# A change to a kernel

A Trainium2 kernel in Tile. Each change is traced through the code before it is run; then its result is given, and at the end why.

## The inputs

From the reference program:

~~~python
D_MODEL = 1024
BATCH = 1
SEQ = 1024
DEPTH = 2
GRID_W = 64
CTX_LEN = 256
N_ATT_HEADS = 4
ATT_HEAD_DIM = 64
ATT_V_DIM = 2 * ATT_HEAD_DIM
QK_WIDTH = N_ATT_HEADS * 2 * ATT_HEAD_DIM
ATT_WIDTH = N_ATT_HEADS * ATT_V_DIM
CONV_WIDTH = D_MODEL // 4
CONV_WIDTH_K = 3
FOURIER_WIDTH = D_MODEL // 4
FOURIER_GROUPS = 4
FOURIER_GROUP_DIM = FOURIER_WIDTH // FOURIER_GROUPS
MIX_WIDTH = ATT_WIDTH + CONV_WIDTH + FOURIER_WIDTH
IN_WIDTH = 2 * QK_WIDTH + ATT_WIDTH + 3 * CONV_WIDTH + FOURIER_WIDTH
SPLITS = (QK_WIDTH, 2 * QK_WIDTH, 2 * QK_WIDTH + ATT_WIDTH,
          2 * QK_WIDTH + ATT_WIDTH + CONV_WIDTH,
          2 * QK_WIDTH + ATT_WIDTH + 2 * CONV_WIDTH,
          2 * QK_WIDTH + ATT_WIDTH + 3 * CONV_WIDTH)
D_FF = 4 * D_MODEL
Q_BLOCK = 128
ROPE_BASE = 10000.0
LN_EPS = 1e-5
RMS_EPS = 1e-5
DEEPNORM_ALPHA = (2 * DEPTH) ** 0.25
DEEPNORM_BETA = (8 * DEPTH) ** -0.25
kernel_name = "hymba_diffattn_conv_fnet_deepnorm_trunk"
def setup_inputs(seed: int = 0) -> dict:
    key = jax.random.key(seed)
    ks = jax.random.split(key, 20)
    f32 = jnp.float32
    D = D_MODEL
    x = jax.random.normal(ks[0], (BATCH, SEQ, D), f32)
    c = jax.random.normal(ks[1], (BATCH, D), f32)
    ctx = jax.random.normal(ks[2], (BATCH, CTX_LEN, D), f32)
    c_ctx = jax.random.normal(ks[3], (D,), f32)
    w_mod = jax.random.normal(ks[4], (DEPTH, D, 6 * D), f32) * D ** -0.5
    b_mod = jax.random.normal(ks[5], (DEPTH, 6 * D), f32) * 0.02
    col_scale = jnp.ones((IN_WIDTH,), f32).at[2 * QK_WIDTH:2 * QK_WIDTH + ATT_WIDTH].set(DEEPNORM_BETA)
    w_in = jax.random.normal(ks[6], (DEPTH, D, IN_WIDTH), f32) * D ** -0.5 * col_scale
    diff_lambda = jax.random.normal(ks[7], (DEPTH, 4, ATT_HEAD_DIM), f32) * 0.1
    subln_w = 1.0 + 0.02 * jax.random.normal(ks[8], (DEPTH, ATT_V_DIM), f32)
    conv_w = jax.random.normal(ks[9], (DEPTH, CONV_WIDTH_K, CONV_WIDTH), f32) * CONV_WIDTH_K ** -0.5
    conv_b = jax.random.normal(ks[10], (DEPTH, CONV_WIDTH), f32) * 0.02
    w_out = jax.random.normal(ks[11], (DEPTH, MIX_WIDTH, D), f32) * MIX_WIDTH ** -0.5 * DEEPNORM_BETA
    ln1_g = 1.0 + 0.02 * jax.random.normal(ks[12], (DEPTH, D), f32)
    ln1_b = 0.02 * jax.random.normal(ks[13], (DEPTH, D), f32)
    w_up = jax.random.normal(ks[14], (DEPTH, D, D_FF), f32) * D ** -0.5 * DEEPNORM_BETA
    w_down = jax.random.normal(ks[15], (DEPTH, D_FF, D), f32) * D_FF ** -0.5 * DEEPNORM_BETA
    ln2_g = 1.0 + 0.02 * jax.random.normal(ks[16], (DEPTH, D), f32)
    ln2_b = 0.02 * jax.random.normal(ks[17], (DEPTH, D), f32)
    return {"x": x, "c": c, "ctx": ctx, "c_ctx": c_ctx, "w_mod": w_mod, "b_mod": b_mod,
            "w_in": w_in, "diff_lambda": diff_lambda, "subln_w": subln_w, "conv_w": conv_w,
            "conv_b": conv_b, "w_out": w_out, "ln1_g": ln1_g, "ln1_b": ln1_b, "w_up": w_up,
            "w_down": w_down, "ln2_g": ln2_g, "ln2_b": ln2_b}
def setup_inputs(seed=0):
    import zlib
    import numpy as np
    out = dict(_drawn_inputs(seed))
    spreads = {}
    factors = {'b_mod': 2.808, 'diff_lambda': 3.539, 'subln_w': 8.0, 'conv_b': 8.0}
    for name, (base, spread) in spreads.items():
        noise = np.random.default_rng([zlib.crc32(name.encode()), seed]).standard_normal(out[name].shape)
        drawn = base * np.exp(spread * noise) if base else spread * noise
        out[name] = __import__('jax').numpy.asarray(drawn.astype(out[name].dtype))
    for name, factor in factors.items():
        out[name] = (out[name] * factor).astype(out[name].dtype)
    return out
~~~

## The kernel

This version passes the check below. Parts that the changes do not touch are left out, as marked.

~~~python
import math
import numpy as np
import concourse.bacc as bacc
import concourse.bass as bass
import concourse.tile as tile
from concourse import mybir
from concourse.bass_utils import run_bass_kernel_spmd
F32 = mybir.dt.float32
F32R = mybir.dt.float32r
AF = mybir.ActivationFunctionType
ALU = mybir.AluOpType
AX = mybir.AxisListType
PSUM = bass.MemoryType.PSUM
DRAM = bass.MemoryType.DRAM
D = 1024
SEQ = 1024
CTX = 256
TOK = SEQ + CTX
DEPTH = 2
NH = 4
FF = 4096
KT = D // 128
NFF = FF // 128
ALPHA = (2 * DEPTH) ** 0.25
SCALE = 64 ** -0.5
LN_EPS = 1e-5
# ... lines 27 to 48 left out
FL = 2
# ... lines 50 to 69 left out
NPL = 2
# ... lines 71 to 77 left out
    wm = a["w_mod"]
# ... lines 79 to 102 left out
    half = 32
# ... lines 104 to 133 left out
class Prog:
# ... lines 135 to 141 left out
        self.wsrc, self.wrdy, self.wraw = [], [], []
# ... lines 143 to 151 left out
    def s5(self, dt=F32, shape=(128, 1280)):
        return self.sp.tile(list(shape), dt, tag="s5", bufs=self.N5, name=self.nm("a"))
    def s4(self, dt=F32, shape=(128, 1024)):
        return self.s4p.tile(list(shape), dt, tag="s4", bufs=self.N4, name=self.nm("b"))
    def t5(self, dt=F32, shape=(128, 1280)):
        return self.s4p.tile(list(shape), dt, tag="t5", bufs=12, name=self.nm("t"))
    def mw(self):
        return self.s4p.tile([128, 2, 256], F32, tag="mw", bufs=2, name=self.nm("w"))
# ... lines 160 to 173 left out
    def sm(self, shape, dt=F32, bufs=4, tag=None):
        tag = tag or "sm" + "x".join(map(str, shape))
        return self.cp.tile(list(shape), dt, tag=tag, bufs=bufs, name=self.nm("c"))
    def cst(self, shape, dt=F32):
        n = self.nm("k")
        return self.cp.tile(list(shape), dt, tag=n, bufs=1, name=n)
    def p3(self):
        t = self.pp.tile([128, 3, 512], F32, tag="p3", bufs=2, name=self.nm("p"))
        return t.rearrange("p a b -> p (a b)")
    def p2(self):
        return self.pp.tile([128, 2, 512], F32, tag="p2", bufs=4, name=self.nm("q"))
    def p1(self):
        return self.pp.tile([128, 512], F32, tag="p1", bufs=self.NP1, name=self.nm("q"))
    def dr(self, shape, dt=F32):
        n = self.nm("d")
        return self.dp.tile(list(shape), dt, tag=n, bufs=1, name=n)
    def load(self, dst, src):
        if dst.dtype == F32R:
            dst = dst.bitcast(F32)
        self.last_load = self.nc.sync.dma_start(dst, src).ins
# ... lines 194 to 197 left out
    def lo(self, out, x, hi, eng=None):
        (eng or self.nc.vector).tensor_tensor(out, x, hi, op=ALU.subtract)
    def mm3(self, out, lh, ll, rh, rl, start, stop, on=False):
        mm = self.nc.tensor.matmul
        mm(out, lh, rh, start=start, stop=False, skip_group_check=on)
        mm(out, lh, rl, start=False, stop=False, skip_group_check=on)
        mm(out, ll, rh, start=False, stop=stop, skip_group_check=on)
# ... lines 205 to 231 left out
        self.mhalf = self.cst([128, 10])
        nc.vector.memset(self.mhalf, -0.5)
        self.sT = self.cst([128, KT, 2])
        nc.scalar.activation(self.sT, c, AF.Exp, scale=-1.0)
# ... lines 236 to 244 left out
        self.grow = {}
# ... lines 246 to 261 left out
        sm = self.cst([128, 2, 2])
        nc.vector.reduce_sum(sm, pr, axis=AX.X)
# ... lines 264 to 275 left out
        acc = {}
        def job(q, kt):
            cs = slice(256 * q, 256 * q + 256)
            def load():
                w = self.mw()
                with self.tc.issue_after(self.anchor):
                    self.load(w, self.a["wmr"][idx, :, kt:kt + 2, cs])
                return w
# ... lines 284 to 307 left out
        for load, run in self.mod_jobs(idx):
# ... lines 309 to 318 left out
        for i, (_, run) in enumerate(jobs):
# ... lines 320 to 327 left out
        ps = self.tailp()
# ... lines 329 to 349 left out
    def fold(self, l, which, lc, ch, vecs):
        nc = self.nc
        A = self.sm([128, 2, KT], bufs=4, tag="fold")
# ... lines 353 to 358 left out
    def first_xmod(self):
        nc = self.nc
        X, raw, wm, pm, rs = [], {}, {}, {}, {}
# ... lines 362 to 414 left out
        PS = [[(s0, a[:, 0:512]), (s1, a[:, 512:1024])],
# ... lines 416 to 418 left out
        W = []
# ... lines 420 to 454 left out
        raw = self.s4(F32, shape)
        self.load(raw, src)
        hi = self.s4(F32R, shape)
        lo = (los or self.s4)(F32R, shape)
# ... lines 459 to 461 left out
    def pre(self, X, groups, per, ahead=0):
        ws = [self.wget() for _ in range(2)]
        self.wq_fill(ahead)
        ps = [None, None]
# ... lines 466 to 480 left out
        wh, wl = self.wrdy.pop(0)
        ps = self.p3()
# ... lines 483 to 508 left out
        hi, lo = self.hl_out.pop(0)
# ... lines 510 to 515 left out
        hi, lo = self.s5(F32R), self.s5(F32R)
# ... lines 517 to 521 left out
    def vproj(self, X, l, pair):
# ... lines 523 to 525 left out
        for t in range(TOK // 128):
            ps = self.p1()
            sl = slice(128 * t, 128 * t + 128)
            for kt in range(KT):
                xh, xl = X[kt]
                wh, wl = w[kt // 4]
# ... lines 532 to 567 left out
    def fourier1(self, f, n):
# ... lines 569 to 573 left out
        R = self.s5(F32, [128, 10, 128])
# ... lines 575 to 597 left out
        hi = self.s5(F32R, [128, 10, 128])
        lo = self.s5(F32R, [128, 10, 128])
# ... lines 600 to 629 left out
    def fourier2(self, b, n):
        nc = self.nc
        P = n // 256
# ... lines 633 to 638 left out
        hi, lo = self.comps[b]
# ... lines 640 to 651 left out
        def s2(k):
# ... lines 653 to 655 left out
            for i in range(2):
                r = 2 * k + i
                sl = slice(128 * r, 128 * r + 128)
# ... lines 659 to 700 left out
    def in_proj(self, X, l, PS=None):
        with self.tc.manual_schedule():
            self.in_steps(X, l, PS)
    def in_steps(self, X, l, PS):
# ... lines 705 to 720 left out
        def tail():
# ... lines 722 to 822 left out
        for _ in bg:
# ... lines 824 to 839 left out
    def head_load(self, h, l):
# ... lines 841 to 843 left out
        Q, K = [], []
# ... lines 845 to 856 left out
    def att_S(self, h, qb, keys, p):
        nc = self.nc
        Q, K = self.heads[h]
# ... lines 860 to 862 left out
        ps = self.p3()
# ... lines 864 to 870 left out
    def att_C(self, l, h, b, sums):
        nc = self.nc
        Q, K = self.heads[h]
        qs = slice(SEQ + 128 * b, SEQ + 128 * b + 128)
        ks = slice(SEQ, TOK)
        ps = self.p3()
# ... lines 877 to 883 left out
        S = [sums[:, 8 + b:9 + b], self.sm([128, 1], bufs=12)]
# ... lines 885 to 958 left out
        ps = self.p1()
# ... lines 960 to 973 left out
        for _ in range(Y2):
# ... lines 975 to 988 left out
        hi = self.s5(F32R)
        lo = self.s5(F32R)
        self.hl[h] = hi, lo
# ... lines 992 to 1001 left out
        hi, lo = self.hl[3]
# ... lines 1003 to 1017 left out
    def attention_steps(self, l):
# ... lines 1019 to 1023 left out
        st = {}
# ... lines 1025 to 1044 left out
        self.hl = {}
        O = self.out_proj_setup(l)
        v1(V1[0])
        for i in range(N + LAG + 1):
            T = []
            k = i - LAG
            if 0 <= k < N:
# ... lines 1052 to 1055 left out
                T = [self.att_T(E, Ec and Ec[0], st["aT", kh, kqb], kb, g) for g in range(3)]
# ... lines 1057 to 1062 left out
            if i < N:
# ... lines 1064 to 1068 left out
                S = [sums[:, qb + b:qb + b + 1], self.sm([128, 1], bufs=12)]
# ... lines 1070 to 1124 left out
            if 0 <= k < N:
# ... lines 1126 to 1128 left out
                elif kh and kqb == FQ[0] * 2:
                    tails.append(self.att_fin(l, kh - 1, *st["h", kh - 1]))
# ... lines 1131 to 1134 left out
        self.hl[3] = self.s5(F32R), self.s5(F32R)
        fin = self.att_last(l, *st["h", NH - 1])
        O.start2()
        for j, k in enumerate(FE[1:]):
            next(fin, None)
# ... lines 1140 to 1144 left out
        for _ in fin:
            pass
        self.mt_store(3, *self.hl[3], TOK if l == 0 else SEQ)
# ... lines 1148 to 1150 left out
        return O.finish()
    def stats(self, st):
        nc = self.nc
        mv = self.sm([128, 2], bufs=4, tag="mv")
# ... lines 1155 to 1163 stand in the diff
        self.load(t, ap.to_broadcast([128, D]))
        return t
    def to_T(self, ys, A, B, v, X, t0):
        nc = self.nc
        w = 128 * len(ys)
        keep = None
        for kp in range(KT // 2):
            if keep:
                self.nc.sync.dma_start(*keep)
            pt = self.p1()
            tmp = self.s4(F32, [128, 512])
            for k in range(2):
                kt = 2 * kp + k
                for i, y in enumerate(ys):
                    nc.tensor.transpose(pt[:, w * k + 128 * i:w * k + 128 * i + 128],
                                        y[:, 128 * kt:128 * kt + 128], self.ident)
            for k in range(2):
                kt = 2 * kp + k
                hi, lo = X[kt]
                sl = slice(t0, t0 + w)
                pk = pt[:, w * k:w * k + w]
                tk = tmp[:, w * k:w * k + w]
                nc.scalar.activation(hi[:, sl], pk, AF.Identity, bias=B[:, v, kt:kt + 1],
                                     scale=A[:, v, kt:kt + 1])
# ... lines 1188 to 1190 left out
                else:
                    nc.scalar.activation(tk, pk, AF.Identity, bias=B[:, v, kt:kt + 1],
                                         scale=A[:, v, kt:kt + 1])
# ... lines 1194 to 1200 left out
    def out_proj_setup(self, l):
        nc = self.nc
        n = TOK if l == 0 else SEQ
        T = n // 128
        W, ld, gs, X2, xr, ys, s6, P = {}, {}, {}, [], {}, {}, {}, {}
        st = {}
        self.yn = {}
        self.XF = self.dr([KT, 128, SEQ if l else TOK])
        def mload(t, parts):
            sl = slice(128 * t, 128 * t + 128)
# ... lines 1211 to 1215 left out
        def rload(t):
            if t < T:
                if t in (0, 9):
                    v = int(t > 8)
                    gs[v] = self.bcast(self.grow[(l, 2, v)], self.s5(F32, [128, D]))
                xr[t] = self.s4()
                self.load(xr[t], self.xres[t])
        def raff(t):
            if l and t < T:
                nc.gpsimd.tensor_tensor(xr[t], xr[t], st["lg"], op=ALU.mult)
                nc.gpsimd.tensor_tensor(xr[t], xr[t], st["lb"], op=ALU.add)
        def mms(t, c, kts):
# ... lines 1228 to 1233 left out
            sl = slice(128 * t, 128 * t + 128)
# ... lines 1235 to 1261 left out
        def evac(t, c):
            if c == 0:
                ys[t] = self.s4()
                s6[t] = self.sm([128, 2, 6], bufs=3)
            h = slice(c, c + 512)
            nc.vector.tensor_tensor(ys[t][:, h], P.pop((t, c)), gs[int(t >= 8)][:, h], op=ALU.mult)
# ... lines 1268 to 1291 left out
        def turn(t):
            work.append(self.to_T([ys.pop(t), ys.pop(t + 1)], *st["AB"], int(t >= 8), X2, 128 * t))
# ... lines 1294 to 1347 left out
        self.X2d = {t: self.dr([128, D]) for t in range(T)}
# ... lines 1349 to 1351 left out
            def load():
                if q not in G:
                    G[q] = [[self.ma() for _ in range(2)]
                            for _ in range(2)]
                    for i in range(2):
                        c = slice(512 * q + 256 * i, 512 * q + 256 * i + 256)
                        for j in range(2):
                            self.load(G[q][j][i], self.a["lnr"][l, j:j + 1, c].to_broadcast([128, 256]))
                w = self.mw()
                self.load(w.rearrange("p a b -> p (a b)"), self.yn[t][:, cs])
                return w
# ... lines 1363 to 1388 left out
    def mlp_blocks(self, X2, l):
        nc = self.nc
        T, HB = SEQ // 128, SEQ // 2
        NG = (NFF // 2 - NPL) // 2
        act, v, g = nc.scalar, nc.vector, nc.gpsimd
        self.gs, self.wraw = {}, []
# ... lines 1395 to 1398 left out
        def back(k=1):
# ... lines 1400 to 1413 left out
        def sum_add(k):
# ... lines 1415 to 1423 left out
        def sum_split(k):
# ... lines 1425 to 1431 left out
        def plain(f, tasks):
            wh, wl = self.wrdy.pop(0)
            ps = self.p3()
            h = 0
            for c in (0, 512):
                for k0 in (0, 4):
                    for kt in range(k0, k0 + 4):
                        xh, xl = X2[kt]
                        self.mm3(ps[:, c:c + 512], wh[:, kt], wl[:, kt], xh[:, c:c + 512], xl[:, c:c + 512],
                                 kt == 0, kt == KT - 1)
                    for q in tasks.get(h, ()):
                        q()
                    h += 1
            return plain_evac(f, ps)
        ready = self.ready
        st = [plain_evac(f, ready[f]) for f in range(2)]
# ... lines 1448 to 1452 left out
        P = lambda fn, *a: (lambda: fn(*a))
# ... lines 1454 to 1464 left out
        NP = NFF // 2
        R, F, U, W = {}, {}, {}, {}
        seq = [(NPL, 1), (NPL, 2), (NPL + 1, 1), (NPL + 1, 2)]
# ... lines 1468 to 1471 left out
        def wload(p):
            if p < NP:
                R[p] = [self.s4(F32, [128, KT, 128]) for _ in range(2)]
                for i in range(2):
                    self.load(R[p][i], self.a["wu"][l, 2 * p + i])
        def wsum(n):
# ... lines 1478 to 1494 left out
        def whi(n):
            if n < N:
                F[n] = [y[:, HB:SEQ].rearrange("p (k f) -> p k f", k=4) for y in X2[n % 4]]
                act.copy(F[n][0], W[n])
        def wlo(n):
            if n < N:
                self.lo(F[n][1], W.pop(n), F[n][0])
# ... lines 1502 to 1507 left out
        Q, H, todo = {}, {}, []
# ... lines 1509 to 1511 left out
        def evac(n):
            p, i = seq[n]
            a, b, c = Q[p]
            if i == 1:
                H[p] = [self.s5(F32, [128, 2, HB]) for _ in range(2)]
            q, r = H[p][:2]
            y = None
            if i in (1, 6):
                act.copy(q[:, int(i == 6)], a)
            elif i == 7:
                act.copy(r[:, 1], a)
                y = r[:, 1]
                return lambda: v.tensor_tensor(y, c, y, op=ALU.add), lambda: square(y)
            elif i == 2:
                y = q[:, 0]
                v.tensor_tensor(y, b, y, op=ALU.add)
            elif i == 4:
                act.activation(r[:, 0], a, AF.Relu)
                return None, lambda: act.activation(r[:, 0], r[:, 0], AF.Square)
            elif i == 3:
                y = q[:, 1]
                v.tensor_tensor(y, c, y, op=ALU.add)
                Q.pop(p)
            return None, None if y is None else (lambda: square(y))
# ... lines 1536 to 1559 left out
        down = self.down_blocks(l, NG)
# ... lines 1561 to 1588 left out
        for _ in bg:
# ... lines 1590 to 1593 left out
        for _ in down:
            pass
    def mlp_blocks0(self, X2, l):
        nc = self.nc
        n = TOK
        T, HB, Q2 = n // 128, n // 2, n // 4
        NG = (NFF // 2 - NPL) // 2
        act, v, g = nc.scalar, nc.vector, nc.gpsimd
        self.gs, self.wraw = {}, []
# ... lines 1603 to 1611 left out
        def tail():
# ... lines 1613 to 1617 left out
        def back(k=1):
# ... lines 1619 to 1632 left out
        def sum_add(k):
# ... lines 1634 to 1642 left out
        def sum_split(k):
# ... lines 1644 to 1649 left out
        WP = {}
# ... lines 1651 to 1654 left out
        def pconv(f):
# ... lines 1656 to 1658 left out
            act.copy(hi, raw)
            self.lo(lo, raw, hi)
            WP[f] = hi, lo
        def plain(f, tasks):
            wh, wl = WP.pop(f)
            ps = self.p3()
            h = 0
            for c, w in chunks(n):
                for k0 in (0, 4):
                    for kt in range(k0, k0 + 4):
                        xh, xl = X2[kt]
                        self.mm3(ps[:, c:c + w], wh[:, kt], wl[:, kt], xh[:, c:c + w], xl[:, c:c + w],
                                 kt == 0, kt == KT - 1)
                    for q in tasks.get(h, ()):
                        q()
                    h += 1
            return plain_evac(f, ps)
        B = {1: lambda k: [y[:, :HB] for y in X2[k]],
             2: lambda k: [y[:, :HB] for y in X2[k + 4]],
             3: lambda k: [y[:, HB:] for y in X2[k + 4]],
             5: lambda k: [y[:, :HB] for y in TS[k][0]],
             6: lambda k: [y[:, HB:] for y in TS[k][0]],
             7: lambda k: [y[:, :HB] for y in TS[k][1]],
# ... lines 1682 to 1691 stand in the diff
                R[p] = [self.s4(F32, [128, KT, 128]) for _ in range(2)]
                for i in range(2):
                    self.load(R[p][i], self.a["wu"][l, 2 * p + i])
        def wsum(n):
            if n >= N:
                return
            p, i = seq[n]
# ... lines 1699 to 1703 left out
            elif i == 6:
                v.tensor_tensor(U[p][:, 1], U[p][:, 0], a11, op=ALU.subtract)
            elif i == 7:
                v.tensor_tensor(a21, a11, a21, op=ALU.subtract)
            elif i == 3:
                v.tensor_tensor(a12, a12, U[p][:, 1], op=ALU.subtract)
# ... lines 1710 to 1716 stand in the diff
                self.lo(F[n][1], W.pop(n), F[n][0])
        def prod(n, o, start):
            hi, lo = F.pop(n)
            i = seq[n][1]
            for h in range(2):
                c = slice(Q2 * h, Q2 * h + Q2)
                for k in range(4):
                    xh, xl = B[i](k)
                    self.mm3(o[:, h, :Q2], hi[:, k], lo[:, k], xh[:, c], xl[:, c], start and k == 0, k == 3, not start)
        Q, H = {}, {}
# ... lines 1727 to 1730 left out
        def evac(n):
            p, i = seq[n]
            ps = Q[p][i][:, :, :Q2]
            h = H.setdefault(p, {})
            y = None
            if i == 1:
                h["q"] = self.t5(F32, [128, 2, HB])
            if i == 7:
                h["r"] = self.t5(F32, [128, 2, HB])
            if i in (1, 6):
                act.copy(two(h["q"][:, int(i == 6)]), ps)
            elif i == 7:
                y = h["r"][:, 1]
                act.copy(two(y), ps)
                c = Q[p][5][:, :, :Q2]
                return lambda: v.tensor_tensor(two(y), c, two(y), op=ALU.add), lambda: square(y)
            elif i == 2:
                y = h["q"][:, 0]
                v.tensor_tensor(two(y), ps, two(y), op=ALU.add)
            elif i == 4:
                y = h["r"][:, 0]
                act.activation(two(y), ps, AF.Relu)
                Q.pop(p)
                return None, lambda: act.activation(y, y, AF.Square)
            elif i == 3:
                y = h["q"][:, 1]
                v.tensor_tensor(two(y), ps, two(y), op=ALU.add)
            return None, None if y is None else (lambda: square(y))
        def hsums(p, k):
            h = H[p]
            q, r = h["q"], h["r"]
            if k == 0:
                h["s"], h["t"] = self.t5(F32, [128, 2, HB]), self.t5(F32, [128, 2, HB])
            s, t = h["s"], h["t"]
            o, x, y, op = ((s[:, 0], q[:, 1], r[:, 1], ALU.add), (t[:, 0], q[:, 0], q[:, 1], ALU.subtract),
                           (s[:, 1], s[:, 0], q[:, 0], ALU.subtract), (t[:, 1], r[:, 0], s[:, 1], ALU.subtract))[k]
            v.tensor_tensor(o, x, y, op=op)
        def hstore(p):
            h = H.pop(p)
            n = p - NPL
# ... lines 1771 to 1774 left out
        P = lambda fn, *a: (lambda: fn(*a))
        ready = self.ready
        praw(2)
        praw(3)
        st = [plain_evac(f, ready[f]) for f in range(2)]
        pconv(2)
        sum_load(0)
# ... lines 1782 to 1797 stand in the diff
            q = Q.setdefault(p, {})
            q[i] = q[{6: 1, 7: 1, 4: 1, 3: 5}[i]] if i in (6, 7, 4, 3) else self.p2()
            prod(k, q[i], i in (1, 2, 5))
            nxt = evac(k)
            whi(k + 3)
# ... lines 1803 to 1808 stand in the diff
            post = nxt[1]
            if k == 0:
                st[3]()
            if p > NPL and i in (5, 6):
                hsums(p - 1, 0 if i == 5 else 2)
# ... lines 1814 to 1827 stand in the diff
            while tails or self.tailq:
                tail()
# ... lines 1830 to 1836 stand in the diff
        self.sbuf(20)
        for _ in down:
            pass
    def down_blocks(self, l, NG):
        nc = self.nc
        n = SEQ if l else TOK
        T, HB, NB = n // 128, n // 2, D // 2
        act, v, g = nc.scalar, nc.vector, nc.gpsimd
        TH = T // 2
# ... lines 1846 to 1850 left out
        seq = [(n, i) for n in range(NG) for i in order]
        prods = [(n, i, t) for n in range(NG) for i, t in steps]
        acc = [None] * T
        RW, RH, FW, FH, TT = {}, {}, {}, {}, {}
        def wload(n, j, m):
            if n < NG:
                f = 2 * NPL + 4 * n
                RW[n, j, m] = (self.s4 if n or l else self.s5)(F32, [128, 2, NB])
                self.load(RW[n, j, m], self.a["wd"][l, f:f + 4].rearrange("(e j) p d -> j p e d", j=2)
                          [j][:, :, NB * m:NB * m + NB])
# ... lines 1861 to 1863 left out
        def form(n, i):
            w = lambda j, m: RW[n, j, m]
            if i == 5:
                TT[n, 1] = self.s5(F32, [128, 2, NB])
                (g if n else v).tensor_tensor(TT[n, 1], w(0, 1), w(0, 0), op=ALU.subtract)
                x = TT[n, 1]
            elif i == 6:
                TT[n, 2] = self.s5(F32, [128, 2, NB])
                g.tensor_tensor(TT[n, 2], w(1, 1), TT[n, 1], op=ALU.subtract)
                x = TT[n, 2]
            elif i == 7:
                g.tensor_tensor(w(0, 1), w(1, 1), w(0, 1), op=ALU.subtract)
                x = w(0, 1)
            elif i == 4:
                g.tensor_tensor(w(1, 0), w(1, 0), TT[n, 2], op=ALU.subtract)
# ... lines 1879 to 1882 left out
            FH[n, i] = hh, hl = self.s5(F32R, [128, 2, HB]), self.s5(F32R, [128, 2, HB])
            act.copy(hh, h)
            yield
            FW[n, i] = wh, wl = self.s5(F32R, [128, 2, NB]), self.s5(F32R, [128, 2, NB])
# ... lines 1887 to 1893 stand in the diff
            c = slice(128 * t, 128 * t + 128)
            for e in range(2):
                self.mm3(ps, hh[:, e, c], hl[:, e, c], wh[:, e], wl[:, e], start and e == 0, e == 1, not start)
        to = {1: (0, 0), 5: (1, 1), 6: (0, 1), 3: (0, 1), 7: (1, 1), 2: (0, 0), 4: (1, 0)}
# ... lines 1898 to 1908 left out
        for n in range(NG):
            for x in loads:
                flat.append((lambda n=n, x=x: wload(n, *x[2:])) if x[0] == "w" else (lambda n=n, x=x: hload(n, x[1])))
# ... lines 1912 to 1925 left out
        f = form(*seq[0])
        next(f)
        yield
        next(f)
        for _ in f:
            pass
        yield
# ... lines 1933 to 1938 stand in the diff
        xr = {}
        self.acc = acc
        gate = lambda t: self.gs[int(t >= 8)][:, :D]
        def rload(t):
            if t < T:
                xr[t] = self.s5()
                self.load(xr[t][:, :D], self.X2d[t])
        def fold(t):
            if t < T:
                y = acc[t]
# ... lines 1949 to 1973 stand in the diff
            HR.append(raw[:, :n])
        def hconv():
            raw = HR.pop(0)
            hi, lo = self.s5(F32R), self.s5(F32R)
            act.copy(hi[:, :n], raw)
            self.lo(lo[:, :n], raw, hi[:, :n], g)
            H.append((hi, lo))
        def hl(f):
            hraw(f)
            hconv()
        def gload(v=0):
            self.gs[v] = self.bcast(self.grow[(l, 5, v)], self.s5()[:, :D])
        n = SEQ if l else TOK
        N = len(prods)
        P = lambda fn, *a: (lambda: fn(*a))
        if l:
            tail = [[gload], [P(wl, 0)], [P(wl, 1), wm], [P(wl, 2), wm], [P(wl, 3), wm],
                    [wm, P(rload, 0), P(rload, 1)], [P(hl, 0), P(hl, 1)], [P(fold, 0), P(hl, 2), P(fold, 1)],
# ... lines 1992 to 1999 stand in the diff
            while len(evq) > k or any(e[1] is bank for e in evq):
                a, ps, first = evq.pop(0)
                if first:
                    act.copy(a, ps)
# ... lines 2004 to 2009 stand in the diff
                    pass
                j = k // TH + 2
                fm = iter(())
                if j < len(seq):
                    loads_to(11 * seq[j][0] + need[seq[j][1]] + 4)
# ... lines 2015 to 2030 stand in the diff
        if l:
            self.lastW = W
# ... lines 2033 to 2054 stand in the diff
    def wload(self):
        if self.wsrc:
            src, shape, _ = self.wsrc.pop(0)
            raw = self.s4(F32, shape)
            self.load(raw, src)
            self.wraw.append(raw)
    def wconv(self, eng=None, late=False):
        if self.wraw:
            raw = self.wraw.pop(0)
            hi, lo = self.s4(F32R, raw.shape), self.s4(F32R, raw.shape)
            self.nc.scalar.copy(hi, raw)
            self.wlo = lambda: self.lo(lo, raw, hi, eng)
            if not late:
                self.wlo()
            self.wrdy.append((hi, lo))
    def finish_last(self, l, H, lo, banks, pre):
        nc = self.nc
        T = SEQ // 128
        lg = self.bcast(self.a["lnr"][l, 2:3])
        lb = self.bcast(self.a["lnr"][l, 3:4])
        W = self.lastW
        P = {}
        halves = (slice(0, 512), slice(512, 1024))
        def mm(t, c, r):
            sl = slice(128 * t, 128 * t + 128)
            if (t, c) not in P:
                P[t, c] = banks[(2 * t + c // 512) % 8]
            for i in r:
# ... lines 2083 to 2092 stand in the diff
        def fin2(t):
            nc.vector.tensor_tensor(o[t], o[t], lb, op=ALU.add)
            self.store(self.out[128 * t:128 * t + 128], o.pop(t))
        st, o = {}, {}
        for t in range(T):
            pre(t)
            y = self.acc[t]
            s6 = self.sm([128, 2, 6], bufs=3)
# ... lines 2101 to 2104 left out
            for k, c in enumerate((0, 512)):
                mm(t, c, range(3, 4) if t == 0 else range(4))
                nc.vector.tensor_tensor(y[:, c:c + 512], P.pop((t, c)), y[:, c:c + 512], op=ALU.add)
                nc.vector.bn_stats(s6[:, k], y[:, c:c + 512])
                if k == 0 and t:
                    fin1(t - 1)
                if k == 0 and t > 1:
# ... lines 2112 to 2126 stand in the diff
    def finish(self, l):
        with self.tc.manual_schedule():
            return self.finish_steps(l)
    def finish_steps(self, l):
# ... lines 2131 to 2185 stand in the diff
                                        self.acc[t0 + j][:, 128 * kt:128 * kt + 128], self.ident)
            v = int(t0 >= 8)
            sl = slice(128 * t0, 128 * t0 + w)
            for i, kt in reversed(list(enumerate(kts))):
                hi, lo = X[kt]
# ... lines 2191 to 2230 stand in the diff
        for kt in range(FO, KT):
            seq += [(1, kt - FO), (0, kt)]
        seq += [(1, kt) for kt in range(KT - FO, KT)]
        for kt in range(KT):
            for i, k in seq[2 * kt:2 * kt + 2]:
                part(i, k, 0, 512)
            if kt >= FT:
                turn(4, 4, (kt - FT,), self.p1())
        for kt in range(KT):
            if kt < FT:
                turn(4, 4, (KT - FT + kt,), self.p1())
            for i in range(2):
                part(i, kt, 512, 512)
            if kt % 2 == 1:
                turn(8, 2, (kt - 1, kt), self.p1())
            if kt == 0:
                self.wload()
        self.wconv()
# ... lines 2249 to 2251 left out
        self.ready = [[(slice(0, SEQ), p[:, :SEQ])] for p in ps]
        return X
def build(nc, a, out, upto=99):
    Prog.N5 = 25
    with tile.TileContext(nc, schedule_with_timeline_sim=True) as tc:
        with tc.tile_pool(name="cp", bufs=1) as cp, tc.tile_pool(name="sp", bufs=1) as sp, \
             tc.tile_pool(name="dp", bufs=1, space=DRAM) as dp:
            P = Prog(nc, tc, a, out, (cp, sp, dp))
            with tc.manual_schedule():
                P.setup()
                X, PS = P.first_xmod()
            P.xres = {t: a["xn"][128 * t:128 * t + 128] for t in range(10)}
            step = 0
            for l in range(DEPTH):
                for f in (lambda: P.in_proj(X, l, P.ready if l else PS), lambda: P.attention(l), lambda: None,
# ... lines 2267 to 2270 left out
                    if step % 5 == 1:
                        X2 = r
                    if step % 5 == 4:
                        X = r
# ... lines 2275 to 2287 left out
~~~

## The check

Each version is built for the chip and then run in the instruction-level simulator with its race detector on. The run must end, and the outputs must be finite and agree with the reference within bounds. A version can fail by a data race, a semaphore race, a deadlock, NaN or inf, wrong values, a read of memory that it has not written, or a refusal by the build. The simulator fills memory that was never written with NaN and refuses most reads of bytes that still belong to an earlier tile. Tile gives a tile its slot at its first write; tiles of one tag take their slots in the order in which the code first writes them, while other ready work may be reordered; a deadlock over slots is found when the kernel is built.

## Change 1, to the kernel above

~~~diff
--- before.py
+++ after.py
@@ -1155,9 +1155,10 @@
         nc.vector.bn_aggr(mv, st)
         r = self.sm([128, 1], bufs=12)
         nc.vector.tensor_scalar(r, mv[:, 1:2], LN_EPS, None, op0=ALU.add)
+        m = self.sm([128, 1], bufs=12)
+        nc.vector.tensor_scalar(m, mv[:, 0:1], -1.0, None, op0=ALU.mult)
         nc.gpsimd.tensor_tensor(r, r, self.mhalf[:, 0:1], op=ALU.pow)
-        m = self.sm([128, 1], bufs=12)
-        nc.vector.scalar_tensor_tensor(m, mv[:, 0:1], -1.0, r, op0=ALU.mult, op1=ALU.mult)
+        nc.gpsimd.tensor_tensor(m, m, r, op=ALU.mult)
         return r, m, mv[:, 0:1]
     def bcast(self, ap, t=None):
         t = self.s4() if t is None else t
@@ -1682,10 +1683,11 @@
              4: lambda k: [y[:, HB:] for y in TS[k][1]]}
         NP = NFF // 2
         R, F, U, W = {}, {}, {}, {}
-        seq = [(NPL, 1), (NPL, 2)]
-        for p in range(NPL, NP):
-            seq += [(p, 5), (p, 6)] + [(p, 2)] * (p > NPL) + [(p, 7), (p, 3)]
-            seq += [(p + 1, 1)] * (p < NP - 1) + [(p, 4)]
+        a, b = NPL, NPL + 1
+        seq = [(a, 1), (a, 2), (b, 1), (a, 5), (a, 6), (b, 2), (a, 7), (a, 3), (a, 4)]
+        seq += [(b, 5), (b, 6), (b + 1, 1), (b, 7), (b, 3), (b, 4)]
+        for p in range(b + 1, NP):
+            seq += [(p, 5), (p, 6), (p, 2), (p, 7)] + [(p + 1, 1)] * (p < NP - 1) + [(p, 3), (p, 4)]
         N = len(seq)
         def wload(p):
             if p < NP:
@@ -1710,7 +1712,12 @@
             W[n] = {1: a11, 2: a12, 3: a12, 4: a22, 7: a21}[i] if i not in (5, 6) else U[p][:, i - 5]
         def whi(n):
             if n < N:
-                F[n] = [y[:, HB:HB + 512].rearrange("p (k f) -> p k f", k=4) for y in X2[n % 4]]
+                if n < 2:
+                    y = self.t5(F32R)
+                    y = y[:, :512], y[:, 512:1024]
+                else:
+                    y = [y[:, HB:HB + 512] for y in X2[n % 4]]
+                F[n] = [x.rearrange("p (k f) -> p k f", k=4) for x in y]
                 act.copy(F[n][0], W[n])
         def wlo(n):
             if n < N:
@@ -1782,16 +1789,13 @@
         st.append(plain(2, {0: [P(sum_add, 0), P(pconv, 3)], 1: [st[0], P(sum_load, 1), P(sum_split, 0)],
                             2: [st[1], P(wload, NPL), P(sum_add, 1)], 3: [P(sum_split, 1), P(sum_load, 2), back],
                             4: [P(sum_add, 2), back], 5: [P(sum_split, 2), P(sum_load, 3)]}))
-        st.append(plain(3, {0: [P(sum_add, 3)], 1: [P(sum_split, 3), st[2], P(wload, NPL + 1)], 2: [back], 3: [back],
-                            4: [back], 5: [back]}))
+        st.append(plain(3, {0: [P(sum_add, 3)], 1: [P(sum_split, 3), P(wload, NPL + 1), P(wsum, 0), P(wsum, 1)], 2: [lambda: st[2](), back], 3: [back],
+                            4: [P(whi, 0), P(wlo, 0)], 5: [P(whi, 1), P(wlo, 1)]}))
         self.psum(0)
         self.tailp = lambda: self.p2().rearrange("p a b -> p (a b)")
-        for n_ in range(4):
+        for n_ in range(2, 4):
             wsum(n_)
-        for n_ in range(3):
-            whi(n_)
-        for n_ in range(2):
-            wlo(n_)
+        whi(2)
         down = self.down_blocks(l, NG)
         post = None
         for k, (p, i) in enumerate(seq):
@@ -1803,6 +1807,8 @@
             wlo(k + 2)
             if nxt[0]:
                 nxt[0]()
+            if i == 3:
+                wload(p + 2)
             wsum(k + 4)
             if post:
                 post()
@@ -1814,14 +1820,12 @@
                 hsums(p - 1, 1 if i == 5 else 3)
             if i == 6 and p > NPL:
                 hstore(p - 1)
-            if i == 3:
-                wload(p + 2)
             if i == 7:
                 tail()
             if i == 4:
                 tail()
             back(BKU[i])
-            if p == NP - 1 and i in (2, 7, 3):
+            if p == NP - 1 and i in (6, 2, 7, 3, 4):
                 next(down)
         post()
         for _ in bg:
@@ -1830,7 +1834,6 @@
         self.flush_bg()
         while tails:
             tail()
-        next(down)
         for k in range(4):
             hsums(NP - 1, k)
         hstore(NP - 1)
@@ -1887,7 +1890,7 @@
             act.copy(wh, x)
             self.lo(hl, h, hh)
             yield
-            self.lo(wl, x, wh, g)
+            self.lo(wl, x, wh, g if n or l else v)
         def prod(n, i, t, ps, start):
             hh, hl = FH[n, i]
             wh, wl = FW[n, i]
@@ -1933,6 +1936,8 @@
         loads_to(7 if l else 6)
         for _ in form(*seq[1]):
             pass
+        if l == 0:
+            yield
         self.psum(8)
         bk = {"x": [self.p1() for _ in al], "y": [self.p1() for _ in range(8 - TH)]}
         W, H, S, HR = [], [], [], []
@@ -1949,25 +1954,24 @@
                 g.tensor_tensor(y, y, gate(t), op=ALU.mult)
                 v.scalar_tensor_tensor(y, xr.pop(t)[:, :D], ALPHA, y, op0=ALU.mult, op1=ALU.add)
                 rload(t + 2)
-        def fold_late(t):
-            if t < T:
-                g.tensor_tensor(acc[t], acc[t], gate(t), op=ALU.mult)
-            if t >= FL:
-                y = acc[t - FL]
-                v.scalar_tensor_tensor(y, xr.pop(t - FL)[:, :D], ALPHA, y, op0=ALU.mult, op1=ALU.add)
-                rload(t - FL + 2)
         def wl(f):
             raw = self.s5()
             self.load(raw[:, :D], self.a["wd"][l, f])
             S.append(raw[:, :D])
-        def wm(scale=True):
+        def wm():
             raw = S.pop(0)
-            if scale:
-                g.tensor_tensor(raw, raw, gate(0), op=ALU.mult)
+            g.tensor_tensor(raw, raw, gate(0), op=ALU.mult)
             hi, lo = self.s4(F32R), self.s4(F32R)
             act.copy(hi, raw)
             self.lo(lo, raw, hi)
             W.append((hi, lo))
+        def whi():
+            hi, lo = self.s4(F32R), self.s4(F32R)
+            act.copy(hi, S[0])
+            W.append((hi, lo))
+        def wlo():
+            hi, lo = W[-1]
+            self.lo(lo, S.pop(0), hi)
         def hraw(f):
             raw = self.s5()
             self.load(raw[:, :n], self.HL[f])
@@ -1992,8 +1996,9 @@
                     [P(hl, 3), P(fold, 2), P(fold, 3)]]
             tail = {N - 4 * (9 - a) + b: f for a, fs in enumerate(tail) for b, f in enumerate(fs)}
         else:
-            tail = {-16: P(wl, 0), -13: P(wl, 1), -12: P(wm, False), -10: P(hraw, 0), -9: P(wm, False), -8: P(hraw, 1),
-                    -7: hconv, -6: gload, -5: hconv, -4: P(gload, 1), -3: P(rload, 0), -2: P(rload, 1)}
+            tail = {-20: P(wl, 0), -18: P(wl, 1), -16: whi, -15: wlo, -14: P(wl, 2), -13: whi, -12: wlo,
+                    -11: P(hraw, 0), -10: whi, -9: wlo, -8: hconv, -7: P(hraw, 1), -6: P(wl, 3), -5: hconv,
+                    -4: [P(hraw, 2), P(hraw, 3)], -3: [gload, P(rload, 0)], -2: hconv, -1: whi}
             tail = {N + k: f for k, f in tail.items()}
         evq = []
         def evac(k, bank=None):
@@ -2004,6 +2009,7 @@
                 else:
                     v.tensor_tensor(a, ps, a, op=ALU.add)
         fm = iter(())
+        lag = 2 if l else 1
         for k, (n_, i, t) in enumerate(prods):
             if k % TH == 0:
                 for _ in fm:
@@ -2015,16 +2021,17 @@
                     fm = form(*seq[j])
             b, w = where(i, t)
             ps = bk[b][w]
-            evac(2, ps)
+            evac(lag, ps)
             prod(n_, i, t, ps, i in (1, 5, 2))
             r, c = to[i]
             if acc[t + TH * r] is None:
                 acc[t + TH * r] = self.s4()
             evq.append((acc[t + TH * r][:, NB * c:NB * c + NB], ps, n_ == 0 and first.get(i) == (r, c)))
-            evac(2)
+            evac(lag)
             next(fm, None)
             if k in tail:
-                tail[k]()
+                for q in tail[k] if isinstance(tail[k], list) else [tail[k]]:
+                    q()
             if k == 7 and l:
                 self.later()
         evac(0)
@@ -2033,22 +2040,10 @@
             self.finish_last(l, H, lambda: None, bk["x"] + bk["y"], lambda t: fold(t + 4))
             yield
             return
-        tasks = {0: [P(hraw, 2), P(wl, 2)], 1: [P(wl, 3)], 2: [hconv, P(hraw, 3)], 3: [wm], 4: [hconv], 5: [wm],
-                 T - 1: [P(fold_late, T + i) for i in range(FL)]}
-        for t in range(T):
-            c = slice(128 * t, 128 * t + 128)
-            for m in range(2):
-                ps = (bk["x"] + bk["y"])[(2 * t + m) % 8]
-                evac(2, ps)
-                d = slice(NB * m, NB * m + NB)
-                for e in range(2):
-                    self.mm3(ps, H[e][0][:, c], H[e][1][:, c], W[e][0][:, d], W[e][1][:, d], e == 0, e == 1)
-                evq.append((acc[t][:, d], ps, False))
-            evac(0)
-            fold_late(t)
-            for f in tasks.get(t, ()):
-                f()
-        self.lastW, self.lastH = W[2:], H[2:]
+        wlo()
+        hconv()
+        self.gs[1] = self.bcast(self.grow[(l, 5, 1)])
+        self.lastW, self.lastH, self.xr = W, H, xr
         self.psum(2)
         self.tailp = self.p1
         yield
@@ -2083,10 +2078,8 @@
                 self.mm3(P[t, c], H[i][0][:, sl], H[i][1][:, sl], W[i][0][:, c:c + 512], W[i][1][:, c:c + 512],
                          i == 0, i == 3)
         def fin1(t):
-            r, mv = st.pop(t)
-            m = self.sm([128, 1], bufs=12)
+            r, m, _ = st.pop(t)
             y = self.acc[t]
-            nc.vector.scalar_tensor_tensor(m, mv[:, 0:1], -1.0, r, op0=ALU.mult, op1=ALU.mult)
             nc.scalar.activation(y, y, AF.Identity, bias=m, scale=r)
             o[t] = self.s4()
             nc.gpsimd.tensor_tensor(o[t], y, lg, op=ALU.mult)
@@ -2112,15 +2105,10 @@
                     fin2(t - 2)
             if t == T - 1:
                 fin2(t - 1)
-            mv = self.sm([128, 2], bufs=4, tag="mv")
-            nc.vector.bn_aggr(mv, s6)
-            r = self.sm([128, 1], bufs=12)
-            nc.vector.tensor_scalar(r, mv[:, 1:2], LN_EPS, None, op0=ALU.add)
-            nc.gpsimd.tensor_tensor(r, r, self.mhalf[:, 0:1], op=ALU.pow)
-            st[t] = r, mv
+            st[t] = r, _, mean = self.stats(s6)
         x = self.s4()
         for c in halves:
-            nc.vector.scalar_tensor_tensor(y[:, c], y[:, c], mv[:, 0:1], lg[:, c], op0=ALU.subtract, op1=ALU.mult)
+            nc.vector.scalar_tensor_tensor(y[:, c], y[:, c], mean, lg[:, c], op0=ALU.subtract, op1=ALU.mult)
         for c in halves:
             nc.vector.scalar_tensor_tensor(x[:, c], y[:, c], r, lb[:, c], op0=ALU.mult, op1=ALU.add)
             self.store(self.out[128 * t:128 * t + 128, c], x[:, c])
@@ -2131,55 +2119,55 @@
         nc = self.nc
         T = TOK // 128
         A, B = self.fold(l + 1, 2, l, 0, (0, 1))
-        W = {0: self.lastW, 1: []}
+        W, H = self.lastW, self.lastH
         X, F = [], []
-        st, raws = {}, []
+        s6, st = {}, {}
         self.xres = {}
         self.wraw = []
-        def wraw(f):
-            raw = self.s4()
-            self.load(raw, self.a["wd"][l, f])
-            raws.append(raw)
-        def wmul(i):
-            nc.gpsimd.tensor_tensor(raws[i], raws[i], self.gs[1], op=ALU.mult)
-        def wconv():
-            raw = raws.pop(0)
-            hi, lo = self.s5(F32R, [128, D]), self.s5(F32R, [128, D])
-            nc.scalar.copy(hi, raw)
-            self.lo(lo, raw, hi, nc.gpsimd)
-            W[1].append((hi, lo))
-        def fin(t):
-            r, mv = st.pop(t)
-            m = self.sm([128, 1], bufs=12)
+        xr = self.xr
+        def rload(t):
+            if t < T:
+                xr[t] = self.s4() if t == T - 1 else self.s5()
+                self.load(xr[t][:, :D], self.X2d[t])
+        def half(t, c):
+            ps = self.p1()
+            sl = slice(128 * t, 128 * t + 128)
+            for i in range(4):
+                self.mm3(ps, H[i][0][:, sl], H[i][1][:, sl], W[i][0][:, c:c + 512], W[i][1][:, c:c + 512],
+                         i == 0, i == 3)
+            y = self.acc[t][:, c:c + 512]
+            nc.vector.tensor_tensor(y, ps, y, op=ALU.add)
+        def gate(t):
             y = self.acc[t]
-            nc.vector.scalar_tensor_tensor(m, mv[:, 0:1], -1.0, r, op0=ALU.mult, op1=ALU.mult)
+            nc.gpsimd.tensor_tensor(y, y, self.gs[int(t >= 8)], op=ALU.mult)
+        def resid(t):
+            y = self.acc[t]
+            nc.vector.scalar_tensor_tensor(y, xr.pop(t)[:, :D], ALPHA, y, op0=ALU.mult, op1=ALU.add)
+        def norm(t):
+            y = self.acc[t]
+            s6 = self.sm([128, 2, 6], bufs=3)
+            for k, c in enumerate((0, 512)):
+                nc.vector.bn_stats(s6[:, k], y[:, c:c + 512])
+            r, m, _ = self.stats(s6)
             nc.scalar.activation(y, y, AF.Identity, bias=m, scale=r)
             if t < 8:
                 self.xres[t] = self.dr([128, D])
                 self.store(self.xres[t], y)
         def down(t):
-            sl = slice(128 * t, 128 * t + 128)
-            y = self.acc[t]
-            s6 = self.sm([128, 2, 6], bufs=3)
-            for k, c in enumerate((0, 512)):
-                ps = self.p1()
-                for i in range(2):
-                    hh, hl = self.lastH[i]
-                    wh, wl = W[int(t >= 8)][i]
-                    self.mm3(ps, hh[:, sl], hl[:, sl], wh[:, c:c + 512], wl[:, c:c + 512], i == 0, i == 1)
-                nc.vector.tensor_tensor(y[:, c:c + 512], ps, y[:, c:c + 512], op=ALU.add)
-                nc.vector.bn_stats(s6[:, k], y[:, c:c + 512])
-                if k == 0 and t:
-                    fin(t - 1)
-            mv = self.sm([128, 2], bufs=4, tag="mv")
-            nc.vector.bn_aggr(mv, s6)
-            r = self.sm([128, 1], bufs=12)
-            nc.vector.tensor_scalar(r, mv[:, 1:2], LN_EPS, None, op0=ALU.add)
-            nc.gpsimd.tensor_tensor(r, r, self.mhalf[:, 0:1], op=ALU.pow)
-            st[t] = r, mv
+            if t < T:
+                half(t, 0)
+            if t:
+                resid(t - 1)
+            if t < T:
+                half(t, 512)
+            if t:
+                norm(t - 1)
+            if t < T:
+                gate(t)
+                rload(t + 1)
         def turn(t0, nt, kts, pt):
             w = 128 * nt
-            tmp = self.s4(F32, [128, len(kts), w])
+            tmp = [self.mw().rearrange("p a b -> p (a b)")[:, :w] for _ in kts]
             for i, kt in enumerate(kts):
                 for j in range(nt):
                     nc.tensor.transpose(pt[:, w * i + 128 * j:w * i + 128 * j + 128],
@@ -2191,40 +2179,32 @@
                 pk = pt[:, w * i:w * i + w]
                 s, b = A[:, v, kt:kt + 1], B[:, v, kt:kt + 1]
                 if kt % 2:
-                    nc.vector.tensor_scalar(tmp[:, i], pk, s, b, op0=ALU.mult, op1=ALU.add)
+                    nc.vector.tensor_scalar(tmp[i], pk, s, b, op0=ALU.mult, op1=ALU.add)
                 else:
-                    nc.scalar.activation(tmp[:, i], pk, AF.Identity, bias=b, scale=s)
+                    nc.scalar.activation(tmp[i], pk, AF.Identity, bias=b, scale=s)
                     nc.scalar.activation(hi[:, sl], pk, AF.Identity, bias=b, scale=s)
-                    self.lo(lo[:, sl], tmp[:, i], hi[:, sl], nc.gpsimd)
+                    self.lo(lo[:, sl], tmp[i], hi[:, sl], nc.gpsimd)
             for i, kt in enumerate(kts):
                 if kt % 2:
                     hi, lo = X[kt]
-                    nc.scalar.copy(hi[:, sl], tmp[:, i])
-                    self.lo(lo[:, sl], tmp[:, i], hi[:, sl], nc.gpsimd)
+                    nc.scalar.copy(hi[:, sl], tmp[i])
+                    self.lo(lo[:, sl], tmp[i], hi[:, sl], nc.gpsimd)
         def part(i, kt, c, w):
             wh, wl = F[i]
             self.mm3(ps[i][:, c:c + w], wh[:, kt], wl[:, kt], X[kt][0][:, c:c + w], X[kt][1][:, c:c + w],
                      kt == 0, kt == KT - 1)
         self.in_push(l + 1)
-        wraw(2)
-        wraw(3)
         for t in range(T):
             down(t)
-            if t < 2:
-                wmul(t)
-                self.wload()
-            if t in (2, 3):
-                wconv()
-            if t == 4:
-                self.wconv(nc.gpsimd)
-            if t == 4:
-                X += [(self.s5(F32R), self.s5(F32R)) for _ in range(KT)]
             if 5 <= t <= 8:
+                X += [(self.s5(F32R), self.s5(F32R)) for _ in range(2)]
                 turn(0, 4, (2 * t - 10, 2 * t - 9), self.p3())
             if t == 8:
-                self.wconv(nc.vector, True)
-        self.wlo()
-        fin(T - 1)
+                self.wload()
+                self.wconv()
+                self.wload()
+        self.wconv()
+        down(T)
         F += [self.wrdy.pop(0), self.wrdy.pop(0)]
         ps = [self.p3(), self.p3()]
         seq = [(0, kt) for kt in range(FO)]
~~~

### Trace

1. The hunks, in order.
- `stats`: `m` becomes -mean on the vector engine, then a gpsimd multiply by `r`. Tag `sm128x1`, 12 slots.
- `mlp_blocks0`: new `seq`. `whi` takes a `t5` tile for n < 2. `wsum`, `whi` and `wlo` of 0 and 1 move into `plain(3)`. `wload(p + 2)` moves ahead of `wsum(k + 4)`. `next(down)` runs after 6, 2, 7, 3, 4 of the last p, and the later call is gone.
- `down_blocks`: engine of one `lo`, a `yield` for l == 0, new `whi`/`wlo`, a new tail table, `lag`, and the final four-column loop removed; `gs[1]` goes to `s4`.
- `finish_last`: uses `stats`.
- `finish_steps`: four-column products, gate, residual and norm; `tmp` moves to `mw`; `X` grows in pairs; weight loads move to t == 8.

2. `stats`. The engine operands are three [128,1] SBUF tiles, so gpsimd is legal. Is `m` equal to the old value? -mean·r in both. `mv` is still returned as a slice. At most a few `r, m` pairs live against 12 slots. In `finish_last`, `st[t] = r, _, mean = self.stats(s6)` stores the tuple and unpacks it; `fin1` reads `r, m, _`, and the last t uses `mean` and `r`. Closed.

3. Product order in `seq`, a=2, b=3: indices 0..8 are a1 a2 b1 a5 a6 b2 a7 a3 a4, then 9..14 are b5 b6 (4,1) b7 b3 b4, then 15.. are (4,5) (4,6) (4,2) (4,7) (5,1) (4,3) (4,4). The last p has 5 6 2 7 3 4. Bank 1 must take 1, 6, 7, 4 in order, and 7 must read bank 5 before 3 adds to it. All rows keep this, and `nxt[0]` of 7 is issued in its own iteration.

4. In-place weights. Does `wsum` of 3 overwrite `a12` before `wlo` of 2 has read it? Iteration k issues `whi(k+3)`, `wlo(k+2)`, `wsum(k+4)`. The gap must be at least 2 indices: a 1→7, b 5→13, middle p 3, last p exactly 2, where `wlo` stands before `wsum` in the same iteration. Closed by that order.

5. Is R[p] loaded in time? At k=7 (a3) `wsum(11)` is (4,1) and needs R[4]; `wload(p + 2)` now precedes it. At k=15 `wsum(19)` is (5,1); R[5] was loaded at k=13. For slots, R[2]'s last reader is `wlo(8)` at k=6, before the load at k=7; R[3]'s is `wlo(14)` at k=12, before k=13. Closed.

6. PSUM `p2`, four slots. After a5 the holders are a1, b1, a5; a2 ended at its evacuation. b2 makes four and ends at k=5. A tail at k=6 would find the fourth slot free. At b7 the holders are b1, b5, (4,1), plus a tail if there is one. No cycle.

7. `F` tiles. `plain(3)` still reads `X2[n][:, HB:]`, so 0 and 1 need another place; they take `t5`, written as columns 0:512 and 512:1024. `whi(2)` runs after `plain(3)`. The ring index (k+3)%4 equals (k-1)%4, already consumed. The `t5` population from H peaks at q_a, r_a, s_a, t_a, q_b, five as in the old order; the two F tiles end at k=1, when only q_a is beside them. The temporary uses in the sum code are left out. `[lambda: st[2](), back]` is two list entries.

8. H order: `hsums(2, ·)` begins at k=9, after a4; the `post` of k=8 runs before it in iteration 9. `hstore` at k=10. The squares of q and r precede the sums. Closed.

9. `next(down)`. Old calls: four; new calls: five, with one extra `yield` before `self.psum(8)`. Part of the generator (lines 1912 to 1925) is left out, but the old fourth call cannot have passed the main loop, whose next `yield` is at the end; so the fifth call ends at or before the new yield. What it adds before `self.sbuf(20)` is `form(seq[1])`, whose tiles are `s5`, and loads with n=0, l=0, whose `RW` is `s5`. Are slots free? The call after 6 comes once `TS[k][0]` has had its last reader, the same state as the old call after 2. The call after 7 precedes the release of `X2[4..7]`, unlike the old third. The call after 3 follows it and the one after 4 follows all products. The allocator order of the hidden loads cannot be counted; no printed line shows a shortage.

10. Down tail, N = 245 if the seven forms each have five steps. W: -16 whi, -15 wlo (raw 0), -13/-12 (raw 1), -10/-9 (raw 2), -1 whi then `wlo()` after the loop (raw 3). H: `hraw` 0 at -11, conversions at -8, -5, -2 and after the loop. Raws 2 and 3 queue in `HR` in order. Four W and four H in matching order. The lists are handled by the `isinstance` line. `lag` 1 evacuates sooner; `evac(lag, ps)` still forces the bank clear before reuse.

11. Arithmetic in `finish_steps`. Old: gate times the accumulator and two columns, plus ALPHA·x, plus two columns with pre-gated weights. New: all four unscaled columns added, `gate(t)` after both halves, `resid(t)` in down(t+1), then norm. `xr[0]` comes from the tail, `rload(t + 1)` supplies the rest, and `down(T)` finishes t=9. The result agrees.

12. `s5`, 25 slots: H holds 8. At t=7, `gs[0]` ends at `gate(7)`, before `rload(8)`. At t=8, `resid(7)` frees xr[7]; X reaches 16 and xr[8] holds one: 8+16+1 = 25, which fits because xr[9] is `s4`.

13. `s4`: at t=8, acc 10, W 8, gs[1] 1, xr[9] 1 = 20, matching `self.sbuf(20)` if the argument is the slot count. `turn` at t=8 is then the last reader of acc 0..3, leaving 16; the load, two conversions and second load reach 19. After t=9, gs[1] and the eight W tiles are gone, and the last `wconv` fits. No cycle; a `tmp` in `s4` would not have fitted early, and it is now `mw`.

14. Does `mw` fit beside these? 25·5120 = 128000 and 20·4096 = 81920 give 209920; two `mw` of 2048 give 214016, 1024 above 208 KiB, the usable size the Trainium skill's SBUF page calls approximate. But the passing `mlp_blocks0` configuration has 25 `s5`, 12 `t5` (61440), at least four R tiles of `s4` (16384, with U besides), giving 205824 before U; its background jobs use `mw` (4096) and `ma` in addition. One U tile in `s4` makes 214016 before `ma`, so that layout is at least as large if U is `s4`. U's allocation and `sbuf` are left out; a refusal is possible but not shown.

15. `turn` indices: t=5 gives kt 0, 1 with X of length 2; t=8 gives 6, 7 with X of length 8. `mw` is 512 wide and w is 512 or 256. Two `mw` per pair are read and freed before the next turn. Two `wrdy` entries exist when `F` pops.

16. `turn(0, 4, …)` first runs at t=5, after `norm(4)`; accumulators 4..7 and 8..9 are read after `down(T)`. The fetch of `X2d` follows `flush_bg`.

17. No certain fault was found. The riskiest new access is the full `s5` pool at t=8, closed by `xr[t] = self.s4() if t == T - 1 else self.s5()`. The remaining doubts are the `mw` space and the slots for the earlier `next(down)`. The forecast is a pass.

Verdict before the run: it passes the check (chance of passing: 77 in 100).

### Result

The version passed the check.

## Why change 1 passed

A near version deadlocked:

~~~text
DeadlockException: Deadlock detected!
Tile b_1872_13158 (needed by I-13159, InstDMACopy from kernel.py::193) is waiting for a slot of tag 's4' of pool 'sq_1507' (bufs=20); all of that tag's slots are held by b_1521_10559, b_1524_10569, b_1527_10581, b_1528_10590, b_1529_10598, b_1531_10608, b_1535_10621, b_1538_10633, b_1543_10670, b_1546_10682, b_1797_12717, b_1798_12718, b_1804_12753, b_1805_12754, b_1807_12780, b_1808_12781, b_1819_12867, b_1820_12868, b_1856_13066, b_1864_13112.
Tile q_1894_13248 (needed by I-13249, InstMatmult from kernel.py::202) is waiting for a slot of tag 'p1' of pool 'pp_1827' (bufs=2); all of that tag's slots are held by q_1879_13180, q_1880_13195.
[cut]
~~~

From that version to this one (the hunks that bear on the fault; 5 others are left out):

~~~diff
--- before.py
+++ after.py
@@ -2130,6 +2128,6 @@
         def rload(t):
             if t < T:
-                xr[t] = self.s4()
-                self.load(xr[t], self.X2d[t])
+                xr[t] = self.s4() if t == T - 1 else self.s5()
+                self.load(xr[t][:, :D], self.X2d[t])
         def half(t, c):
             ps = self.p1()
@@ -2167,8 +2165,8 @@
             if t < T:
                 gate(t)
-                rload(t + 2)
+                rload(t + 1)
         def turn(t0, nt, kts, pt):
             w = 128 * nt
-            tmp = self.s4(F32, [128, len(kts), w])
+            tmp = [self.mw().rearrange("p a b -> p (a b)")[:, :w] for _ in kts]
             for i, kt in enumerate(kts):
                 for j in range(nt):
~~~

The tag that the message names first is `s4`, in `finish_steps`. Ten accumulators and eight `W` tiles hold 18 of 20 slots.

The near version put every later residual there two trips ahead (`rload(t + 2)`), along with `turn`'s `tmp`. One trip of `down` makes 8 tile names and 46 ids, the exact steps from b_1856 to b_1864 to b_1872, so these are `xr[5]`, `xr[6]` and `xr[7]`, the last requested at t=5. X pairs, `p3` and `tmp` then lead exactly to q_1879_13180.

The third residual alone closes no cycle: earlier trips also asked for it and went on. At t=5, `xr[7]` waits for `resid(5)` in `down(6)`. In the manual schedule's vector order that stands behind `turn`'s `tensor_scalar` into `tmp`, and `tmp` shares tag `s4`, whose first writes keep code order, so it waits behind `xr[7]`. The two `p1` tiles held are the halves of `down(6)`, stuck behind it.

Here `xr[t] = self.s4() if t == T - 1 else self.s5()` with `rload(t + 1)`, and `tmp` from `mw`, break both sides. `s4` peaks at 10 + 8 + `gs[1]` + `xr[9]` = 20, and `s5` at 8 + 16 + 1 = 25. The rule comes from the slot order stated under the check and from the message.

On a chip. No chip run of this version is shown, and a pass in the simulator leaves that open.

The trace in hindsight. The forecast was right. Steps 12, 13 and 15 decide it: the slot counts of `s5`, `s4` and `mw`. Step 1 is false in "the final four-column loop removed": that loop ran `for e in range(2)`, two columns. Step 13 is false in "a `tmp` in `s4` would not have fitted early": with residuals in `s5`, 10 + 8 + `gs[1]` = 19, so one `tmp` at t=5 makes 20 and fits. Step 9 is false in "the same state as the old call after 2": product 2 is the last reader of one `F` pair kept in `X2[n % 4]`, so that pair is still held after 6. The trace did not describe the vector-order cycle that the near version met. Step 9 rested on left-out generator lines, step 10 on a conditional 245, and step 14 on unseen U and `sbuf`. The pass settles the doubts about the earlier `next(down)` and the `mw` space; the message confirms 20 slots of `s4`.

To carry over. When prefetched tiles and a scratch tile share one slot tag in a manual schedule, check whether the instruction that frees the oldest prefetch stands, on its engine, behind one that needs the scratch tile requested after the newest prefetch.
